# A change to a kernel

A Trainium2 kernel in Tile. Each change is traced through the code before it is run; then its result is given, and at the end why.

## The inputs

From the reference program:

~~~python
D_MODEL = 1024
BATCH = 1
SEQ = 2048
DEPTH = 1
CTX_LEN = 256
GRID_W = 64
N_HEADS = 8
HEAD_DIM = 64
D_ATT = N_HEADS * HEAD_DIM
WIN_ROWS_MAX = 8
WIN_COLS = 16
D_CONV = 512
CONV_WIDTH = 31
N_GROUPS = 4
EXPERTS_PER_GROUP = 8
N_EXPERTS = N_GROUPS * EXPERTS_PER_GROUP
TOP_K_IN_GROUP = 2
D_EXPERT = 512
MOE_BLOCK = 128
NORM_EPS = 1e-6
NEG_INF = -1e30
Q0 = 0
K0 = Q0 + D_ATT
V0 = K0 + D_ATT
GLU0 = V0 + D_ATT
GA0 = GLU0 + 2 * D_CONV
GB0 = GA0 + D_MODEL
D_IN = GB0 + D_MODEL
kernel_name = "hybrid_natten_conformer_hmoe_dit"
_drawn_inputs = setup_inputs
def setup_inputs(seed: int = 0) -> dict:
    key = jax.random.key(seed)
    ks = jax.random.split(key, 25)
    L, D = DEPTH, D_MODEL
    def nrm(k, shape, s):
        return jax.random.normal(k, shape, jnp.float32) * s
    return {
        "x": nrm(ks[0], (BATCH, SEQ, D), 1.0),
        "c": nrm(ks[1], (BATCH, D), 1.0),
        "ctx": nrm(ks[2], (BATCH, CTX_LEN, D), 1.0),
        "c_ctx": nrm(ks[3], (D,), 1.0),
        "w_mod": nrm(ks[4], (L, D, 6 * D), 0.5 * D ** -0.5),
        "b_mod": nrm(ks[5], (L, 6 * D), 0.01),
        "norm_mix": 1.0 + nrm(ks[6], (L, D), 0.02),
        "w_in": nrm(ks[7], (L, D, D_IN), D ** -0.5),
        "rpb": nrm(ks[8], (L, N_HEADS, 2 * WIN_ROWS_MAX - 1, 2 * WIN_COLS - 1), 0.1),
        "w_att_out": nrm(ks[9], (L, D_ATT, D), D_ATT ** -0.5),
        "conv_w": nrm(ks[10], (L, CONV_WIDTH, D_CONV), CONV_WIDTH ** -0.5),
        "conv_b": nrm(ks[11], (L, D_CONV), 0.01),
        "conv_ln_g": 1.0 + nrm(ks[12], (L, D_CONV), 0.02),
        "conv_ln_b": nrm(ks[13], (L, D_CONV), 0.01),
        "w_conv_out": nrm(ks[14], (L, D_CONV, D), D_CONV ** -0.5),
        "w_o": nrm(ks[15], (L, D, D), D ** -0.5),
        "norm_ffn": 1.0 + nrm(ks[16], (L, D), 0.02),
        "w_router_group": nrm(ks[17], (L, D, N_GROUPS), D ** -0.5),
        "b_router_group": nrm(ks[18], (L, N_GROUPS), 0.01),
        "w_router_expert": nrm(ks[19], (L, D, N_EXPERTS), D ** -0.5),
        "b_router_expert": nrm(ks[20], (L, N_EXPERTS), 0.01),
        "w_exp_gate": nrm(ks[21], (L, N_EXPERTS, D, D_EXPERT), D ** -0.5),
        "w_exp_up": nrm(ks[22], (L, N_EXPERTS, D, D_EXPERT), D ** -0.5),
        "w_exp_down": nrm(ks[23], (L, N_EXPERTS, D_EXPERT, D), D_EXPERT ** -0.5),
        "final_norm": 1.0 + nrm(ks[24], (D,), 0.02),
    }
def setup_inputs(seed=0):
    import zlib
    import numpy as np
    out = dict(_drawn_inputs(seed))
    spreads = {}
    factors = {'ctx': 3.399,
     'b_mod': 5.087,
     'norm_mix': 8.0,
     'rpb': 8.0,
     'conv_b': 8.0,
     'conv_ln_g': 8.0,
     'conv_ln_b': 8.0,
     'norm_ffn': 4.938,
     'b_router_group': 8.0,
     'b_router_expert': 8.0,
     'final_norm': 2.852}
    for name, (base, spread) in spreads.items():
        noise = np.random.default_rng([zlib.crc32(name.encode()), seed]).standard_normal(out[name].shape)
        drawn = base * np.exp(spread * noise) if base else spread * noise
        out[name] = __import__('jax').numpy.asarray(drawn.astype(out[name].dtype))
    for name, factor in factors.items():
        out[name] = (out[name] * factor).astype(out[name].dtype)
    return out
~~~

## The kernel

This version passes the check below. Parts that the changes do not touch are left out, as marked.

~~~python
from contextlib import ExitStack
import concourse.bass as bass
import concourse.tile as tile
from concourse import mybir
F32 = mybir.dt.float32
F32R = mybir.dt.float32r
BF16 = mybir.dt.bfloat16
I32 = mybir.dt.int32
AF = mybir.ActivationFunctionType
OP = mybir.AluOpType
AX = mybir.AxisListType
PSUM = bass.MemoryType.PSUM
DRAM = bass.MemoryType.DRAM
S, D, CTX = 2048, 1024, 256
H, HD = 8, 64
NE, DE = 32, 512
NCH, CW = 4, 512
CT, NT = 256, 2
SK = S + CTX
TAPS = 31
EPS = 1e-6
BIG = 1e30
def _f(ap):
    return ap.bitcast(F32)
class Net:
    def __init__(self, ctx, tc, I, out, scratch):
        self.ctx, self.tc, self.nc = ctx, tc, tc.nc
        self.I, self.out, self.scratch = I, out, scratch
        nc = tc.nc
        self.V, self.A, self.P, self.T, self.SY = nc.vector, nc.scalar, nc.gpsimd, nc.tensor, nc.sync
    def split(self, hi, lo, src):
        self.A.activation(out=hi, in_=src, func=AF.Copy)
        self.V.tensor_tensor(out=lo, in0=src, in1=_f(hi), op=OP.subtract)
    def rstd(self, pool, ss, n, scale):
        V = self.V
        a = pool.tile([128, n], F32, name="rs_a")
        V.tensor_scalar(out=a, in0=ss, scalar1=scale, scalar2=EPS, op0=OP.mult, op1=OP.add)
        r = pool.tile([128, n], F32, name="rs_r")
        self.A.activation(out=r, in_=a, func=AF.Sqrt)
        y = pool.tile([128, n], F32, name="rs_y")
        V.reciprocal(out=y, in_=r)
        V.tensor_tensor(out=r, in0=y, in1=y, op=OP.mult)
        V.tensor_tensor(out=r, in0=r, in1=a, op=OP.mult)
        V.tensor_scalar(out=r, in0=r, scalar1=-0.5, scalar2=1.5, op0=OP.mult, op1=OP.add)
        V.tensor_tensor(out=y, in0=y, in1=r, op=OP.mult)
        return y
    def constants(self):
        ctx, tc, V, P, SY, I = self.ctx, self.tc, self.V, self.P, self.SY, self.I
        cp = self.cp = ctx.enter_context(tc.tile_pool(name="const", bufs=1))
        diff = cp.tile([128, 128], F32, name="diff")
        P.iota(diff, pattern=[[1, 128]], base=0, channel_multiplier=-1, allow_small_or_imprecise_dtypes=True)
        self.ident = cp.tile([128, 128], F32, name="ident")
        V.tensor_scalar(out=self.ident, in0=diff, scalar1=0.0, scalar2=None, op0=OP.is_equal)
        self.tri = cp.tile([128, 128], BF16, name="tri")
        V.tensor_scalar(out=self.tri, in0=diff, scalar1=0.0, scalar2=None, op0=OP.is_gt)
        self.ones = cp.tile([128, 128], BF16, name="ones")
        V.memset(self.ones, 1.0)
        self.mod = cp.tile([128, 48], F32, name="mod")
        self.modc = cp.tile([128, 16], F32, name="modc")
        self.small = {}
        for n, w in (("norm_mix", 8), ("norm_ffn", 8), ("conv_b", 4), ("conv_ln_g", 4), ("conv_ln_b", 4),
                     ("b_mod", 48)):
            t = cp.tile([128, w], F32, name=n)
            self.nc.scalar.dma_start(out=t, in_=I[n])
            self.small[n] = t
        t = cp.tile([128, 4, TAPS], F32, name="conv_w")
        self.nc.scalar.dma_start(out=t, in_=I["conv_w"])
        self.small["conv_w"] = t
    def mod_tiles(self, pool, jkp, js, scb, with_ctx):
        V, A, P, SY, I = self.V, self.A, self.P, self.SY, self.I
        for j in js:
            w = pool.tile([128, D], F32, name="wmod", bufs=4)
            SY.dma_start(out=w, in_=I["w_mod_t"][j])
            scr = jkp.tile([128, D], F32, name="junk")
            V.scalar_tensor_tensor(out=scr, in0=w, scalar=1.0, in1=scb[:, 0, :], op0=OP.mult, op1=OP.mult,
                                   accum_out=self.mod[:, j:j + 1])
            if with_ctx:
                pr = pool.tile([128, D], F32, name="mprod", bufs=2)
                P.tensor_tensor(out=pr, in0=w, in1=scb[:, 1, :], op=OP.mult)
                A.activation(out=pr, in_=pr, func=AF.Copy, accum_out=self.modc[:, j:j + 1])
    def stage_a(self):
        ctx, tc, nc = self.ctx, self.tc, self.nc
        V, A, P, T, SY, I = self.V, self.A, self.P, self.T, self.SY, self.I
# ... lines 84 to 91 left out
        tpp = st.enter_context(tc.tile_pool(name="tp", bufs=2, space=PSUM))
        pjp = st.enter_context(tc.tile_pool(name="pj", bufs=4, space=PSUM))
        jkp = s3.enter_context(tc.tile_pool(name="jk", bufs=1, space=PSUM))
        xp = s3.enter_context(tc.tile_pool(name="x", bufs=2, side="right"))
        mod, modc, small, ident = self.mod, self.modc, self.small, self.ident
        with tc.tile_pool(name="mod", bufs=1) as mp:
            scb = mp.tile([128, 2, D], F32, name="scb")
            SY.dma_start(out=scb, in_=bass.AP(tensor=I["cc"].tensor, offset=I["cc"].offset,
                                              ap=[[0, 128], [D, 2], [1, D]]))
            A.activation(out=scb, in_=scb, func=AF.Silu)
            self.mod_tiles(mp, jkp, list(range(8, 16)) + list(range(8)), scb, True)
        hp = st.enter_context(tc.tile_pool(name="h", bufs=1))
        hTh, hTl = [], []
        for c in range(NCH):
            hTh.append(hp.tile([128, 8, CW], F32R, name=f"hTh{c}"))
            hTl.append(hp.tile([128, 8, CW], F32R, name=f"hTl{c}"))
        wp = st.enter_context(tc.tile_pool(name="w", bufs=2))
        s2 = ExitStack()
        op = s2.enter_context(tc.tile_pool(name="o", bufs=2))
        cxp = s3.enter_context(tc.tile_pool(name="hc", bufs=1, side="right"))
        hTh.append(cxp.tile([128, 8, CTX], F32R, name="hTh4"))
        hTl.append(cxp.tile([128, 8, CTX], F32R, name="hTl4"))
        AB = {}
        def ab(key, m):
            bm = small["b_mod"]
            a = self.cp.tile([128, 8], F32, name="a1" + key)
            b = self.cp.tile([128, 8], F32, name="b1" + key)
            V.tensor_tensor(out=a, in0=m[:, 8:16], in1=bm[:, 8:16], op=OP.add)
            V.scalar_tensor_tensor(out=a, in0=a, scalar=1.0, in1=small["norm_mix"], op0=OP.add, op1=OP.mult)
            V.tensor_tensor(out=b, in0=m[:, 0:8], in1=bm[:, 0:8], op=OP.add)
            AB[key] = a, b
        def load_chunk(c):
            src, nt, key = (I["x"], 4, "x") if c < NCH else (I["ctx"], 2, "c")
            base = c * 4 if c < NCH else 0
            ss = xp.tile([128, 4], F32, name="ss")
            xs = []
            for t in range(nt):
                x = xp.tile([128, D], F32, name="xt", bufs=4)
                nc.scalar.dma_start(out=x, in_=src[(base + t) * 128:(base + t + 1) * 128, :])
                j = jkp.tile([128, D], F32, name="junk")
                A.activation(out=j, in_=x, func=AF.Square, accum_out=ss[:, t:t + 1])
                xs.append(x)
            return xs, ss, nt, key
        def norm_chunk(c, loaded):
            xs, ss, nt, key = loaded
            a1, b1 = AB[key]
            r = self.rstd(xp, ss[:, :nt], nt, 1.0 / D)
            for t in range(nt):
                V.tensor_scalar(out=xs[t], in0=xs[t], scalar1=r[:, t:t + 1], scalar2=None, op0=OP.mult)
            w = nt * 128
            for k in range(8):
                p = tpp.tile([128, CW], F32, name="tp")
                for t in range(nt):
                    T.transpose(p[:, t * 128:(t + 1) * 128], xs[t][:, k * 128:(k + 1) * 128], ident)
                f = xp.tile([128, CW], F32, name="hf")
                A.activation(out=f[:, :w], in_=p[:, :w], func=AF.Identity, scale=a1[:, k:k + 1], bias=b1[:, k:k + 1])
                V.tensor_copy(out=hTh[c][:, k, :], in_=f[:, :w])
                V.tensor_tensor(out=hTl[c][:, k, :], in0=f[:, :w], in1=_f(hTh[c][:, k, :]), op=OP.subtract)
        def load_w(m):
            f = wp.tile([128, 8, 128], F32, name="wf")
            SY.dma_start(out=f, in_=I["w_in"][m])
            h = wp.tile([128, 8, 128], F32R, name="wh")
            l = wp.tile([128, 8, 128], F32R, name="wl")
            self.split(h, l, f)
            return h, l
        def project(w, c):
            n = CW if c < NCH else CTX
            p = pjp.tile([128, CW], F32, name="pj")
            for k in range(8):
                T.matmul(p[:, :n], w[0][:, k, :], hTh[c][:, k, :], start=(k == 0), stop=False)
                T.matmul(p[:, :n], w[0][:, k, :], hTl[c][:, k, :], start=False, stop=False)
                T.matmul(p[:, :n], w[1][:, k, :], hTh[c][:, k, :], start=False, stop=(k == 7))
            return p[:, :n], n
        def do_qk(dst, i, w, c, scale):
            p, n = project(w, c)
            h = op.tile([128, CW], F32R, name="oh")
            l = op.tile([128, CW], F32R, name="ol")
            if scale == 1.0:
                self.split(h[:, :n], l[:, :n], p)
            else:
                A.activation(out=h[:, :n], in_=p, func=AF.Copy, scale=scale)
                V.scalar_tensor_tensor(out=l[:, :n], in0=p, scalar=scale, in1=_f(h[:, :n]), op0=OP.mult, op1=OP.subtract)
            SY.dma_start(out=dst[0, i, :, c * CW:c * CW + n], in_=_f(h[:, :n]))
            SY.dma_start(out=dst[1, i, :, c * CW:c * CW + n], in_=_f(l[:, :n]))
        def do_v(i, w, c):
            p, n = project(w, c)
            nt = n // 128
            f = xp.tile([128, CW], F32, name="hf")
            A.activation(out=f[:, :n], in_=p, func=AF.Copy)
            q = tpp.tile([128, CW], F32, name="tp")
            for t in range(nt):
                T.transpose(q[:, t * 128:(t + 1) * 128], f[:, t * 128:(t + 1) * 128], ident)
            o = xp.tile([128, 4, 2, 128], F32R, name="vs")
# ... lines 185 to 189 left out
        def pop(n):
            for _ in range(n):
                if filler:
                    filler.pop(0)()
        def conv_block(i, u):
            acc = up.tile([128, S], F32, name="cacc")
            cw = small["conv_w"]
            def tap(t):
                if t == 0:
                    V.tensor_scalar(out=acc, in0=u[:, 0:S], scalar1=cw[:, i, 0:1], scalar2=small["conv_b"][:, i:i + 1],
                                    op0=OP.mult, op1=OP.add)
                else:
                    V.scalar_tensor_tensor(out=acc, in0=u[:, t:t + S], scalar=cw[:, i, t:t + 1], in1=acc,
                                           op0=OP.mult, op1=OP.add)
                if t == TAPS - 1:
                    SY.dma_start(out=self.y_s[i], in_=acc)
            for t in range(TAPS):
                filler.append(lambda t=t: tap(t))
        def do_glu(i, u, wa, wg, c):
            pa, n = project(wa, c)
            pg, _ = project(wg, c)
            g = up.tile([128, CW], F32, name="sg")
            A.activation(out=g, in_=pg, func=AF.Sigmoid)
            V.tensor_tensor(out=u[:, 15 + c * CW:15 + (c + 1) * CW], in0=pa, in1=g, op=OP.mult)
        def do_gate(dst, i, w, c):
            p, n = project(w, c)
            g = up.tile([128, CW], F32, name="sg")
            A.activation(out=g, in_=p, func=AF.Sigmoid)
            SY.dma_start(out=dst[i, :, c * CW:(c + 1) * CW], in_=g)
# ... lines 219 to 238 left out
        up = st.enter_context(tc.tile_pool(name="u", bufs=2, side="right"))
        for i in range(4):
            u = up.tile([128, S + 30], F32, name="u")
# ... lines 242 to 265 left out
    def load_split(self, pool, stage, src, n, name):
        r = []
        for k in range(n):
            f = stage.tile([128, D], F32, name="wstage", bufs=2)
            self.SY.dma_start(out=f, in_=src[:, k, :])
            h = pool.tile([128, D], F32R, name=f"{name}h{k}", bufs=1)
            l = pool.tile([128, D], F32R, name=f"{name}l{k}", bufs=1)
            self.split(h, l, f)
            r.append((h, l))
        return r
    def stage_conv(self):
        ctx, tc, nc = self.ctx, self.tc, self.nc
        V, A, P, T, SY, I = self.V, self.A, self.P, self.T, self.SY, self.I
        self.ycg_s = self.scratch("ycg_s", [8, 128, S], F32)
        ident, small = self.ident, self.small
        with ExitStack() as st:
            wp = st.enter_context(tc.tile_pool(name="cw", bufs=1))
            p = st.enter_context(tc.tile_pool(name="cv", bufs=2))
            sp = st.enter_context(tc.tile_pool(name="csp", bufs=4, space=PSUM))
            tp = st.enter_context(tc.tile_pool(name="ctp", bufs=2, space=PSUM))
            pp = st.enter_context(tc.tile_pool(name="cpp", bufs=2, space=PSUM))
            w = self.load_split(wp, p, I["w_conv"], 4, "wc")
            Z = {}
            def prepare(c):
                y = p.tile([128, 4, CW], F32, name="yt")
                SY.dma_start(out=y, in_=self.y_s[:, :, c * CW:(c + 1) * CW].rearrange("i p n -> p i n"))
                mv = p.tile([128, 4, 2], F32, name="mv")
                ps = []
                for t in range(4):
                    q = sp.tile([128, CW], F32, name="cs")
                    for i in range(4):
                        T.transpose(q[:, i * 128:(i + 1) * 128], y[:, i, t * 128:(t + 1) * 128], ident)
                    b = p.tile([128, 6], F32, name="bn")
# ... lines 299 to 303 left out
                for t in range(4):
                    x = p.tile([128, CW], F32, name="cx", bufs=6)
# ... lines 306 to 308 left out
                zh = p.tile([128, 4, CW], F32R, name="zh")
                zl = p.tile([128, 4, CW], F32R, name="zl")
                for i in range(4):
                    q = tp.tile([128, CW], F32, name="ct")
                    for t in range(4):
                        T.transpose(q[:, t * 128:(t + 1) * 128], xs[t][:, i * 128:(i + 1) * 128], ident)
                    z = p.tile([128, CW], F32, name="z")
# ... lines 316 to 321 left out
            for c in range(NCH):
# ... lines 323 to 325 left out
                for m in range(8):
                    g = p.tile([128, CW], F32, name="cg", bufs=4)
                    nc.scalar.dma_start(out=g, in_=self.gb_s[m, :, c * CW:(c + 1) * CW])
                    q = pp.tile([128, CW], F32, name="co")
# ... lines 330 to 336 left out
    def bias_source(self):
        V, SY, I = self.V, self.SY, self.I
        pd = self.scratch("pd", [H, 15, 128], F32)
        with self.tc.tile_pool(name="bs", bufs=1, side="right") as p:
            r = p.tile([120, 31], F32, name="rp")
            SY.dma_start(out=r, in_=I["rpb"])
            t = p.tile([120, 128], F32, name="rpad")
# ... lines 344 to 351 left out
    def stage_attention(self, ap):
        ctx, tc, nc = self.ctx, self.tc, self.nc
        V, A, P, T, SY, I = self.V, self.A, self.P, self.T, self.SY, self.I
        ident = self.ident
        att = self.att = ap.tile([128, 4, S], F32, name="att")
        with ExitStack() as st:
            hp = st.enter_context(tc.tile_pool(name="ah", bufs=2))
            kp = st.enter_context(tc.tile_pool(name="ak", bufs=1))
            wp = st.enter_context(tc.tile_pool(name="aw", bufs=2))
            sp = st.enter_context(tc.tile_pool(name="as", bufs=2, space=PSUM))
            tp = st.enter_context(tc.tile_pool(name="at", bufs=2, space=PSUM))
            op = st.enter_context(tc.tile_pool(name="ao", bufs=2, space=PSUM))
            ck = kp.tile([128, 64], F32, name="ck")
            P.iota(ck, pattern=[[1, 64]], base=0, channel_multiplier=0, allow_small_or_imprecise_dtypes=True)
            cs = kp.tile([128, 1], F32, name="cs")
# ... lines 367 to 370 left out
            cm = kp.tile([128, 64], F32, name="cm")
            c2 = kp.tile([128, 64], F32, name="c2")
# ... lines 373 to 376 left out
            rm = kp.tile([128, 9], F32, name="rm")
# ... lines 378 to 380 left out
            NP, NPT = 3, 2
            Ps = [kp.tile([128, 7, 128], F32, name=f"P{i}") for i in range(NP)]
            for t in Ps:
                V.memset(t, 0.0)
            PTs = [(kp.tile([128, 8, 256], F32R, name=f"PTh{i}"), kp.tile([128, 8, 256], F32R, name=f"PTl{i}"))
# ... lines 386 to 390 left out
            HS = {}
            def load_head(h):
                b, r = h // 2, (h % 2) * 64
                q = hp.tile([128, S], F32R, name="q")
                kk = hp.tile([128, SK], F32R, name="kk")
                kl = hp.tile([64, SK], F32R, name="kl")
                v = hp.tile([128, SK // 128, 128], F32R, name="v")
# ... lines 398 to 403 left out
                E = hp.tile([128, 14, 64], F32, name="E")
# ... lines 405 to 410 left out
                W = hp.tile([128, 9, 64], F32, name="W")
# ... lines 412 to 415 left out
            def qk(n):
                h, j = divmod(n, 16)
                if j == 0:
                    if h == 0:
                        load_head(0)
                    den[h] = wp.tile([128, 16, 2], F32, name="den", bufs=3)
# ... lines 422 to 425 left out
                s = sp.tile([128, 2, 512], F32, name="s")
# ... lines 427 to 434 left out
                mc = wp.tile([128, 2], F32, name="mc", bufs=4)
                V.tensor_reduce(out=mc[:, 0:1], in_=sf[:, 0:256], op=OP.min, axis=AX.X)
                sb = wp.tile([128, 576], F32, name="sb", bufs=2)
# ... lines 438 to 444 left out
            def trans(n):
# ... lines 446 to 454 left out
                for blocks, i in (([2, 3, 4, 5], b0), (second, i0)):
                    m = len(blocks)
                    t = tp.tile([128, 4, 128], F32, name="t")
# ... lines 458 to 460 left out
            def pv(g):
# ... lines 462 to 469 left out
                o = op.tile([128, 256], F32, name="o")
# ... lines 471 to 478 left out
                w = wp.tile([64, 256], F32, name="ot")
                A.activation(out=w, in_=o[64:128], func=AF.Copy)
                V.tensor_tensor(out=att[r:r + 64, h // 2, gg * 256:(gg + 1) * 256], in0=o[0:64], in1=w, op=OP.add)
            def normalise(b):
                rd = wp.tile([128, 16, 2], F32, name="rd")
# ... lines 484 to 487 left out
                for c in range(NCH):
                    t = tp.tile([128, 4, 128], F32, name="t")
                    rx = wp.tile([128, 4, 2, 64], F32, name="rx")
# ... lines 491 to 495 left out
            N = H * 16
# ... lines 497 to 508 left out
    def mod_rest(self):
        V, A, P, T, SY, I = self.V, self.A, self.P, self.T, self.SY, self.I
        nc, tc, mod, small = self.nc, self.tc, self.mod, self.small
        self.rows = self.scratch("rows", [4, D], F32)
        with ExitStack() as st:
            p = st.enter_context(tc.tile_pool(name="mr", bufs=1))
            scb = p.tile([128, D], F32, name="scb2")
            SY.dma_start(out=scb, in_=I["cc"][0:1, :].to_broadcast([128, D]))
            A.activation(out=scb, in_=scb, func=AF.Silu)
            scr = p.tile([128, D], F32, name="mscr")
            for j in range(16, 48):
                w = p.tile([128, D], F32, name="wmod", bufs=2)
# ... lines 521 to 524 left out
            v4 = p.tile([128, 4, 8], F32, name="v4")
# ... lines 526 to 531 left out
    def stage_out(self):
        ctx, tc, nc = self.ctx, self.tc, self.nc
        V, A, P, T, SY, I = self.V, self.A, self.P, self.T, self.SY, self.I
        sc, ident, att = self.scratch, self.ident, self.att
        self.acc_s = sc("acc_s", [S + 128, D], F32)
        self.h2_s = sc("h2_s", [S + 128, D], F32)
        self.tab_s = sc("tab_s", [S * NE, 2], F32)
        cp = self.cp
        base = self.base = cp.tile([128, NE], F32, name="base")
        V.memset(base, 0.0)
        with ExitStack() as st:
            wp = st.enter_context(tc.tile_pool(name="ow", bufs=1))
            with tc.tile_pool(name="ostage", bufs=2, side="right") as sp:
                wa = self.load_split(wp, sp, I["w_att"], 4, "wa")
                wo = self.load_split(wp, sp, I["w_o"], 8, "wo")
                wrf = sp.tile([128, 8, 36], F32, name="wrf", bufs=1)
                SY.dma_start(out=wrf, in_=I["w_r"])
                wr = wp.tile([128, 8, 72], F32R, name="wr")
                self.split(wr[:, :, 0:36], wr[:, :, 36:72], wrf)
            p = st.enter_context(tc.tile_pool(name="ot", bufs=2, side="right"))
            rp = st.enter_context(tc.tile_pool(name="rt", bufs=2, side="right"))
            tp = st.enter_context(tc.tile_pool(name="otp", bufs=2, space=PSUM))
            pp = st.enter_context(tc.tile_pool(name="opp", bufs=4, space=PSUM))
            lp = st.enter_context(tc.tile_pool(name="olp", bufs=1, space=PSUM))
            br = wp.tile([128, 36], F32, name="br")
            SY.dma_start(out=br, in_=I["b_r"].to_broadcast([128, 36]))
            rows = []
            for r in range(3):
                t = wp.tile([128, D], F32, name=f"row{r}")
# ... lines 561 to 563 left out
            it = wp.tile([128, NE, 2], F32, name="it")
# ... lines 565 to 568 left out
            z = p.tile([128, D], F32, name="xn", bufs=3)
# ... lines 570 to 572 left out
            d4 = wp.tile([128, 4], F32, name="d4")
            P.iota(d4, pattern=[[-1, 4]], base=4, channel_multiplier=0, allow_small_or_imprecise_dtypes=True)
            d32 = wp.tile([128, NE], F32, name="d32")
            P.iota(d32, pattern=[[-1, NE]], base=NE, channel_multiplier=0, allow_small_or_imprecise_dtypes=True)
            tok = wp.tile([128, 16], F32, name="tok")
# ... lines 578 to 581 left out
            def merge(c):
                cs = slice(c * CT, (c + 1) * CT)
                ah = p.tile([128, 4, CT], F32R, name="ah", bufs=1)
                al = p.tile([128, 4, CT], F32R, name="al", bufs=1)
                for b in range(4):
                    self.split(ah[:, b, :], al[:, b, :], att[:, b, cs])
                mh = p.tile([128, 8, CT], F32R, name="mh", bufs=1)
                ml = p.tile([128, 8, CT], F32R, name="ml", bufs=1)
                for m in range(8):
                    g = p.tile([128, CT], F32, name="ga", bufs=2)
                    y = p.tile([128, CT], F32, name="yc", bufs=2)
                    nc.scalar.dma_start(out=g, in_=self.ga_s[m, :, cs])
                    nc.scalar.dma_start(out=y, in_=self.ycg_s[m, :, cs])
                    q = pp.tile([128, CW], F32, name="pp")[:, :CT]
# ... lines 596 to 604 left out
            def tokens(c, t, mh, ml):
                r0 = (c * NT + t) * 128
                ts = slice(t * 128, (t + 1) * 128)
                x = p.tile([128, D], F32, name="xo", bufs=2)
                nc.scalar.dma_start(out=x, in_=I["x"][r0:r0 + 128, :])
                xm = p.tile([128, D], F32, name="xm", bufs=1)
                for half in range(2):
                    hs = slice(half * CW, (half + 1) * CW)
                    q = pp.tile([128, CW], F32, name="pp")
# ... lines 614 to 620 left out
                ss = rp.tile([128, 1], F32, name="ss")
                A.activation(out=xm, in_=x, func=AF.Square, accum_out=ss)
                r = self.rstd(rp, ss, 1, 1.0 / D)
                h = p.tile([128, D], F32, name="xn", bufs=3)
                V.scalar_tensor_tensor(out=h, in0=x, scalar=r, in1=a2r, op0=OP.mult, op1=OP.mult)
                P.tensor_tensor(out=h, in0=h, in1=b2r, op=OP.add)
                SY.dma_start(out=self.h2_s[r0:r0 + 128, :], in_=h)
                return h
            def logits(hs):
                lg = lp.tile([128, CT], F32, name="lg")
                for k in range(8):
                    q = tp.tile([128, CT], F32, name="tp")
                    for t in range(NT):
                        T.transpose(q[:, t * 128:(t + 1) * 128], hs[t][:, k * 128:(k + 1) * 128], ident)
                    hh = p.tile([128, CT], F32R, name="h2h")
                    hl = p.tile([128, CT], F32R, name="h2l")
                    self.split(hh, hl, q)
                    if k < 7:
                        T.matmul(lg[:72], wr[:, k, :], hh, start=(k == 0), stop=False)
                        T.matmul(lg[:36], wr[:, k, 0:36], hl, start=False, stop=False)
                    else:
                        T.matmul(lg[:36], wr[:, k, 0:36], hl, start=False, stop=False)
                        T.matmul(lg[:72], wr[:, k, :], hh, start=False, stop=True)
                f = p.tile([72, CT], F32, name="lgf", bufs=1)
                A.activation(out=f, in_=lg[:72], func=AF.Copy)
                q = tp.tile([128, CT], F32, name="tp")
                q4 = q[:, 0:72 * NT].rearrange("p (t e) -> p t e", t=NT)
                for t in range(NT):
                    T.transpose(q4[:, t, :], f[:, t * 128:(t + 1) * 128], ident[:72, :72])
                l = rp.tile([128, NT, 36], F32, name="l")
                V.tensor_tensor(out=l, in0=q4[:, :, 36:72], in1=M4(br, 36), op=OP.add)
                V.tensor_tensor(out=l, in0=q4[:, :, 0:36], in1=l, op=OP.add)
                return l
            def first_max(x, n, dn, nm):
                mx = rp.tile([128, NT], F32, name=nm + "m")
                V.tensor_reduce(out=mx, in_=x, op=OP.max, axis=AX.X)
                o = rp.tile([128, NT, n], F32, name=nm + "o")
                V.tensor_tensor(out=o, in0=x, in1=B4(mx, n), op=OP.is_equal)
                V.tensor_tensor(out=o, in0=o, in1=M4(dn, n), op=OP.mult)
                i = rp.tile([128, NT], F32, name=nm + "i")
                V.tensor_reduce(out=i, in_=o, op=OP.max, axis=AX.X)
                V.tensor_tensor(out=o, in0=M4(dn, n), in1=B4(i, n), op=OP.is_equal)
                return o, mx, i
            def route(c, l):
                gl, el = l[:, :, 0:4], l[:, :, 4:36]
                og, gm, _ = first_max(gl, 4, d4, "g")
                e4 = rp.tile([128, NT, 4], F32, name="e4")
                V.tensor_tensor(out=e4, in0=gl, in1=B4(gm, 4), op=OP.subtract)
                A.activation(out=e4, in_=e4, func=AF.Exp)
                w = rp.tile([128, NT, 2], F32, name="w")
                pg = rp.tile([128, NT], F32, name="pg")
                V.tensor_reduce(out=pg, in_=e4, op=OP.add, axis=AX.X)
                V.reciprocal(out=pg, in_=pg)
                V.tensor_scalar(out=og, in0=og, scalar1=BIG, scalar2=-BIG, op0=OP.mult, op1=OP.add)
                em = rp.tile([128, NT, NE], F32, name="em")
                V.tensor_tensor(out=em.rearrange("p t (g e) -> p t g e", g=4),
                                in0=el.rearrange("p t (g e) -> p t g e", g=4),
                                in1=og[:, :, :, None].to_broadcast([128, NT, 4, 8]), op=OP.add)
                o1, v1, i1 = first_max(em, NE, d32, "a")
                V.scalar_tensor_tensor(out=em, in0=o1, scalar=-3 * BIG, in1=em, op0=OP.mult, op1=OP.add)
                o2, v2, i2 = first_max(em, NE, d32, "b")
                ex = rp.tile([128, NT], F32, name="ex")
                V.tensor_tensor(out=ex, in0=v2, in1=v1, op=OP.subtract)
                A.activation(out=ex, in_=ex, func=AF.Exp)
                r = rp.tile([128, NT], F32, name="r")
                V.tensor_scalar(out=r, in0=ex, scalar1=1.0, scalar2=None, op0=OP.add)
                V.reciprocal(out=r, in_=r)
                src = rp.tile([128, NT, 2, 2], F32, name="src")
                V.tensor_copy(out=src[:, :, :, 0], in_=B4(tok[:, c * NT:(c + 1) * NT], 2))
                V.tensor_tensor(out=src[:, :, 0, 1], in0=r, in1=pg, op=OP.mult)
                V.tensor_tensor(out=src[:, :, 1, 1], in0=src[:, :, 0, 1], in1=ex, op=OP.mult)
                m = rp.tile([128, NT, NE], BF16, name="m")
                V.tensor_tensor(out=m, in0=o1, in1=o2, op=OP.add)
                q = tp.tile([128, CT], F32, name="tp")
                qp, qb = q[:, 0:NE * NT].rearrange("p (t e) -> p t e", t=NT), q[:, 128:128 + NE]
                for t in range(NT):
                    for u in range(t):
                        T.matmul(qp[:, t, :], self.ones, m[:, u, :], start=(u == 0), stop=False)
                    T.matmul(qp[:, t, :], self.tri, m[:, t, :], start=(t == 0), stop=True)
                for t in range(NT):
                    T.matmul(qb, self.ones, m[:, t, :], start=(t == 0), stop=(t == NT - 1))
                pb = rp.tile([128, NT, NE], F32, name="pb")
                V.tensor_tensor(out=pb, in0=qp, in1=M4(base, NE), op=OP.add)
                V.tensor_tensor(out=base, in0=qb, in1=base, op=OP.add)
                ad = rp.tile([128, NT, 2], F32, name="ad")
                for k, (o, i) in enumerate(((o1, i1), (o2, i2))):
                    V.tensor_tensor(out=o, in0=o, in1=pb, op=OP.mult)
                    V.tensor_reduce(out=ad[:, :, k], in_=o, op=OP.add, axis=AX.X)
                    V.tensor_scalar(out=ad[:, :, k], in0=ad[:, :, k], scalar1=float(NE), scalar2=float(NE), op0=OP.mult,
                                    op1=OP.add)
                    V.tensor_tensor(out=ad[:, :, k], in0=ad[:, :, k], in1=i, op=OP.subtract)
                ix = rp.tile([128, NT, 2], I32, name="ix")
                V.tensor_copy(out=ix, in_=ad)
                for t in range(NT):
                    for k in range(2):
                        d = P.indirect_dma_start(
                            out=self.tab_s[:, :], out_offset=bass.IndirectOffsetOnAxis(ap=ix[:, t, k:k + 1], axis=0),
                            in_=src[:, t, k, :], in_offset=None)
                        for o in scat:
                            tc.declare_no_dep(d.ins, o.ins, reason="every assignment has its own slot")
                        scat.append(d)
            for c in range(S // CT):
                mh, ml = merge(c)
                hs = [tokens(c, t, mh, ml) for t in range(NT)]
                route(c, logits(hs))
    def stage_moe(self):
        ctx, tc, nc = self.ctx, self.tc, self.nc
        V, A, P, T, SY, I = self.V, self.A, self.P, self.T, self.SY, self.I
        ident = self.ident
        IO = bass.IndirectOffsetOnAxis
        with ExitStack() as st:
            cp = st.enter_context(tc.tile_pool(name="mc", bufs=1))
            wp = st.enter_context(tc.tile_pool(name="mw", bufs=1))
            sp = st.enter_context(tc.tile_pool(name="ms", bufs=1))
            p = st.enter_context(tc.tile_pool(name="mt", bufs=2))
            tp = st.enter_context(tc.tile_pool(name="mtp", bufs=2, space=PSUM))
            gp = st.enter_context(tc.tile_pool(name="mgp", bufs=2, space=PSUM))
            yp = st.enter_context(tc.tile_pool(name="myp", bufs=1, space=PSUM))
            cnt = cp.tile([1, NE], I32, name="cnt")
            V.tensor_copy(out=cnt, in_=self.base[0:1, :])
            V.tensor_scalar(out=cnt, in0=cnt, scalar1=127, scalar2=None, op0=OP.add)
            V.tensor_scalar(out=cnt, in0=cnt, scalar1=7, scalar2=None, op0=OP.arith_shift_right)
            g2r = cp.tile([128, D], F32, name="g2r")
            SY.dma_start(out=g2r, in_=self.rows[3:4, :].to_broadcast([128, D]))
            slot = cp.tile([128, 2, NE, 2], F32, name="slot")
            SY.dma_start(out=slot, in_=self.tab_s[0:2 * 128 * NE, :].rearrange("(b p e) c -> p b e c", b=2, p=128))
            ids = cp.tile([128, 2, NE], I32, name="ids")
            V.tensor_copy(out=ids, in_=slot[:, :, :, 0])
            _, nblk = nc.values_load_multi_w_load_instructions(
                cnt, min_val=0, max_val=S // 128,
                skip_runtime_bounds_check_because="an expert has at most one slot per token")
            pah = cp.tile([128, 4, 128], F32R, name="pah")
            pal = cp.tile([128, 4, 128], F32R, name="pal")
            pid = cp.tile([128, 1], I32, name="pid")
            pgw = cp.tile([128, 1], F32, name="pgw")
            WG, WD = {}, {}
            def load_expert(e):
                for d, src, n, tag, bufs in ((WG, I["w_gu"], 8, "g", 11), (WD, I["w_d"], 4, "d", 6)):
                    d[e] = []
                    for k in range(n):
                        f = sp.tile([128, D], F32, name="ws", bufs=5)
                        SY.dma_start(out=f, in_=src[e, k])
                        h = wp.tile([128, D], F32R, name="wh" + tag, bufs=bufs)
                        l = wp.tile([128, D], F32R, name="wl" + tag, bufs=bufs)
                        A.activation(out=h, in_=f, func=AF.Copy)
                        eng = P if (tag, k) in (("g", 3), ("d", 1)) else V
                        eng.tensor_tensor(out=l, in0=f, in1=_f(h), op=OP.subtract)
                        d[e].append((h, l))
            def gather(idx):
                x = p.tile([128, D], F32, name="xg")
                P.indirect_dma_start(out=x, out_offset=None, in_=self.h2_s[:, :], in_offset=IO(ap=idx, axis=0))
                return x
            def gate_up(e, x):
                xh = p.tile([128, 8, 128], F32R, name="xh")
                xl = p.tile([128, 8, 128], F32R, name="xl")
                for b in range(2):
                    t = tp.tile([128, 4, 128], F32, name="t")
                    for k in range(4):
                        T.transpose(t[:, k, :], x[:, (b * 4 + k) * 128:(b * 4 + k + 1) * 128], ident)
                    self.split(xh[:, b * 4:b * 4 + 4, :], xl[:, b * 4:b * 4 + 4, :], t)
                g = gp.tile([128, DE], F32, name="g")
                u = gp.tile([128, DE], F32, name="u")
                for k in range(8):
                    h, l = WG[e][k]
                    for o, c in ((g, slice(0, DE)), (u, slice(DE, 2 * DE))):
                        T.matmul(o, xh[:, k, :], h[:, c], start=(k == 0), stop=False)
                        T.matmul(o, xh[:, k, :], l[:, c], start=False, stop=False)
                        T.matmul(o, xl[:, k, :], h[:, c], start=False, stop=(k == 7))
                s = p.tile([128, DE], F32, name="s")
                A.activation(out=s, in_=g, func=AF.Silu)
                V.tensor_tensor(out=s, in0=s, in1=u, op=OP.mult)
                return s
            def down(e):
                y = p.tile([128, D], F32, name="y", bufs=1)
                qs = [yp.tile([128, CW], F32, name=f"y{half}") for half in range(2)]
                for k in range(4):
                    h, l = WD[e][k]
                    for half, q in enumerate(qs):
                        c = slice(half * CW, (half + 1) * CW)
                        T.matmul(q, pah[:, k, :], h[:, c], start=(k == 0), stop=False)
                        T.matmul(q, pah[:, k, :], l[:, c], start=False, stop=False)
                        T.matmul(q, pal[:, k, :], h[:, c], start=False, stop=(k == 3))
                for half, q in enumerate(qs):
                    c = slice(half * CW, (half + 1) * CW)
                    V.scalar_tensor_tensor(out=y[:, c], in0=q, scalar=pgw, in1=g2r[:, c], op0=OP.mult, op1=OP.mult)
                P.indirect_dma_start(out=self.acc_s[:, :], out_offset=IO(ap=pid[:, :1], axis=0), in_=y, in_offset=None,
                                     compute_op=OP.add)
            def pend(s, idx, w):
                t = tp.tile([128, 4, 128], F32, name="t")
                for k in range(4):
                    T.transpose(t[:, k, :], s[:, k * 128:(k + 1) * 128], ident)
                self.split(pah, pal, t)
                V.tensor_copy(out=pid, in_=idx)
                V.tensor_copy(out=pgw, in_=w)
            load_expert(0)
            for e in range(NE):
                x = gather(ids[:, 0, e:e + 1])
                s = gate_up(e, x)
                if e + 1 < NE:
                    load_expert(e + 1)
                if e:
                    down(e - 1)
                pend(s, ids[:, 0, e:e + 1], slot[:, 0, e, 1:2])
                with tc.If(nblk[e] > 1):
                    x = gather(ids[:, 1, e:e + 1])
                    s = gate_up(e, x)
                    down(e)
                    pend(s, ids[:, 1, e:e + 1], slot[:, 1, e, 1:2])
                    with tc.If(nblk[e] > 2):
                        with tc.For_i(2, nblk[e], 1) as b:
                            sl = p.tile([128, 2], F32, name="sl")
                            SY.dma_start(out=sl, in_=self.tab_s.rearrange("(p e) c -> p e c", e=NE)[bass.ds(b * 128, 128), e, :])
                            si = p.tile([128, 1], I32, name="si")
                            V.tensor_copy(out=si, in_=sl[:, 0:1])
                            x = gather(si[:, 0:1])
                            s = gate_up(e, x)
                            down(e)
                            pend(s, si, sl[:, 1:2])
            down(NE - 1)
    def stage_end(self):
        tc, nc = self.tc, self.nc
        V, A, SY, I = self.V, self.A, self.SY, self.I
        with tc.tile_pool(name="fin", bufs=4) as p:
            fn = p.tile([128, D], F32, name="fn", bufs=1)
            SY.dma_start(out=fn, in_=I["final_norm"].to_broadcast([128, D]))
            for t in range(S // 128):
                x = p.tile([128, D], F32, name="fx", bufs=6)
                (SY if t % 2 else nc.scalar).dma_start(out=x, in_=self.acc_s[t * 128:(t + 1) * 128, :])
                j = p.tile([128, D], F32, name="fj")
                ss = p.tile([128, 1], F32, name="fs")
                A.activation(out=j, in_=x, func=AF.Square, accum_out=ss)
                r = self.rstd(p, ss, 1, 1.0 / D)
                V.scalar_tensor_tensor(out=j, in0=x, scalar=r, in1=fn, op0=OP.mult, op1=OP.mult)
                SY.dma_start(out=self.out[t * 128:(t + 1) * 128, :], in_=j)
_INS = ["x", "ctx", "cc", "w_mod_t", "b_mod", "norm_mix", "w_in", "rpb", "w_att", "conv_w", "conv_b", "conv_ln_g",
        "conv_ln_b", "w_conv", "w_o", "norm_ffn", "w_r", "b_r", "w_gu", "w_d", "final_norm"]
def _layout(np, i):
    a = {k: np.asarray(v) for k, v in i.items()}
# ... lines 859 to 874 left out
    for n in ("conv_b", "conv_ln_g", "conv_ln_b"):
        o[n] = col(a[n][0], 4)
    o["w_r"] = kp(np.concatenate([a["w_router_group"][0], a["w_router_expert"][0]], axis=1), 8)
    o["b_r"] = np.concatenate([a["b_router_group"][0], a["b_router_expert"][0]])[None]
    gu = np.stack([a["w_exp_gate"][0], a["w_exp_up"][0]], axis=2)
    o["w_gu"] = gu.reshape(NE, 8, 128, 2 * DE)
    o["w_d"] = a["w_exp_down"][0].reshape(NE, 4, 128, D)
    o["final_norm"] = a["final_norm"].reshape(1, D)
    return o
def build(tc, I, out, scratch=None, stop=None):
    with ExitStack() as ctx:
        if scratch is None:
            dp = ctx.enter_context(tc.tile_pool(name="dram", bufs=1, space=DRAM))
            scratch = lambda n, s, d: dp.tile(s, d, name=n)
# ... lines 889 to 891 left out
        if stop == "a":
            return
        net.bias_source()
        net.stage_conv()
        if stop == "conv":
            return
        with tc.tile_pool(name="att", bufs=1, side="right") as ap:
            net.stage_attention(ap)
            if stop == "att":
                d = scratch("att_s", [128, 4, S], F32)
                tc.nc.sync.dma_start(out=d, in_=net.att)
                return
            net.mod_rest()
            net.stage_out()
        if stop == "out":
            d = scratch("base_s", [128, NE], F32)
            tc.nc.sync.dma_start(out=d, in_=net.base)
            return
        net.stage_moe()
        net.stage_end()
def kernel(**inputs):
# ... lines 913 to 915 left out
    laid = _layout(np, inputs)
    nc = bacc.Bacc("TRN2", target_bir_lowering=False, num_devices=1)
    arrays, I = {}, {}
    for n in _INS:
        v = np.ascontiguousarray(laid[n])
        arrays[f"in_{n}_dram"] = v
        I[n] = nc.dram_tensor(f"in_{n}_dram", v.shape, mybir.dt.from_np(v.dtype), kind="ExternalInput").ap()
    out = nc.dram_tensor("out_0_dram", (S, D), F32, kind="ExternalOutput").ap()
    with tile.TileContext(nc) as tc:
        build(tc, I, out)
    r = run_bass_kernel_spmd(nc, [arrays], core_ids=[0])
    return r.results[0]["out_0_dram"].reshape(1, S, D)
~~~

## The check

Each version is built for the chip and then run in the instruction-level simulator with its race detector on. The run must end, and the outputs must be finite and agree with the reference within bounds. A version can fail by a data race, a semaphore race, a deadlock, NaN or inf, wrong values, a read of memory that it has not written, or a refusal by the build. The simulator fills memory that was never written with NaN and refuses most reads of bytes that still belong to an earlier tile. Tile gives a tile its slot at its first write; tiles of one tag take their slots in the order in which the code first writes them, while other ready work may be reordered; a deadlock over slots is found when the kernel is built. The race detector takes semaphore waits and drains, with what follows from them, as order. Queue order serves between TensorE's matmuls and transposes, except in the row-tile case below; on another engine it does not order a compute instruction's write after an earlier compute instruction's read, whatever the distance. It also counts as data races, when nothing orders them, two engines on one PSUM bank and 32-partition quadrant, reads included; two matmuls from different row tiles of one tiling mode into one bank and quadrant; and two Pool instructions in which different Q7 cores both read or both write the same 16 partitions, the cores being counted from each operand's start partition. A wait on an engine's compute instruction covers its earlier compute instructions. Most reads of SBUF or PSUM bytes last written under another tensor's name are refused, padding included.

## Change 1, to the kernel above

~~~diff
--- before.py
+++ after.py
@@ -16,6 +16,7 @@
 NE, DE = 32, 512
 NCH, CW = 4, 512
 CT, NT = 256, 2
+GB, DB = 11, 6
 SK = S + CTX
 TAPS = 31
 EPS = 1e-6
@@ -751,33 +752,51 @@
                 skip_runtime_bounds_check_because="an expert has at most one slot per token")
             pah = cp.tile([128, 4, 128], F32R, name="pah")
             pal = cp.tile([128, 4, 128], F32R, name="pal")
+            ps = cp.tile([128, DE], F32, name="ps")
+            nid = cp.tile([128, 1], I32, name="nid")
+            ngw = cp.tile([128, 1], F32, name="ngw")
             pid = cp.tile([128, 1], I32, name="pid")
             pgw = cp.tile([128, 1], F32, name="pgw")
+            x1 = cp.tile([128, D], F32, name="x1")
+            V.memset(x1, 0.0)
             WG, WD = {}, {}
-            def load_expert(e):
-                for d, src, n, tag, bufs in ((WG, I["w_gu"], 8, "g", 11), (WD, I["w_d"], 4, "d", 6)):
-                    d[e] = []
-                    for k in range(n):
-                        f = sp.tile([128, D], F32, name="ws", bufs=5)
-                        SY.dma_start(out=f, in_=src[e, k])
-                        h = wp.tile([128, D], F32R, name="wh" + tag, bufs=bufs)
-                        l = wp.tile([128, D], F32R, name="wl" + tag, bufs=bufs)
-                        A.activation(out=h, in_=f, func=AF.Copy)
-                        eng = P if (tag, k) in (("g", 3), ("d", 1)) else V
-                        eng.tensor_tensor(out=l, in0=f, in1=_f(h), op=OP.subtract)
-                        d[e].append((h, l))
-            def gather(idx):
+            def load(d, e, ks):
+                src, tag, bufs = (I["w_gu"], "g", GB) if d is WG else (I["w_d"], "d", DB)
+                for k in ks:
+                    f = sp.tile([128, D], F32, name="ws", bufs=5)
+                    SY.dma_start(out=f, in_=src[e, k])
+                    h = wp.tile([128, D], F32R, name="wh" + tag, bufs=bufs)
+                    l = wp.tile([128, D], F32R, name="wl" + tag, bufs=bufs)
+                    A.activation(out=h, in_=f, func=AF.Copy)
+                    eng = P if (tag, k) in (("g", 4), ("d", 1)) else V
+                    eng.tensor_tensor(out=l, in0=f, in1=_f(h), op=OP.subtract)
+                    d.setdefault(e, []).append((h, l))
+            def gather(idx, x=None):
+                if x is not None:
+                    P.indirect_dma_start(out=x, out_offset=None, in_=self.h2_s[:, :], in_offset=IO(ap=idx, axis=0),
+                                         bounds_check=S - 1, oob_is_err=False)
+                    return x
                 x = p.tile([128, D], F32, name="xg")
                 P.indirect_dma_start(out=x, out_offset=None, in_=self.h2_s[:, :], in_offset=IO(ap=idx, axis=0))
                 return x
-            def gate_up(e, x):
-                xh = p.tile([128, 8, 128], F32R, name="xh")
-                xl = p.tile([128, 8, 128], F32R, name="xl")
+            def rows_t(x, tag=""):
+                xh = p.tile([128, 8, 128], F32R, name="xh" + tag, bufs=1)
+                xl = p.tile([128, 8, 128], F32R, name="xl" + tag, bufs=1)
                 for b in range(2):
                     t = tp.tile([128, 4, 128], F32, name="t")
                     for k in range(4):
                         T.transpose(t[:, k, :], x[:, (b * 4 + k) * 128:(b * 4 + k + 1) * 128], ident)
                     self.split(xh[:, b * 4:b * 4 + 4, :], xl[:, b * 4:b * 4 + 4, :], t)
+                return xh, xl
+            def pend_t():
+                t = tp.tile([128, 4, 128], F32, name="t")
+                for k in range(4):
+                    T.transpose(t[:, k, :], ps[:, k * 128:(k + 1) * 128], ident)
+                self.split(pah, pal, t)
+                V.tensor_copy(out=pid, in_=nid)
+                V.tensor_copy(out=pgw, in_=ngw)
+            def gate_up(e, x, idx, w, mid=None):
+                xh, xl = x
                 g = gp.tile([128, DE], F32, name="g")
                 u = gp.tile([128, DE], F32, name="u")
                 for k in range(8):
@@ -786,10 +805,13 @@
                         T.matmul(o, xh[:, k, :], h[:, c], start=(k == 0), stop=False)
                         T.matmul(o, xh[:, k, :], l[:, c], start=False, stop=False)
                         T.matmul(o, xl[:, k, :], h[:, c], start=False, stop=(k == 7))
+                    if k == 1 and mid:
+                        mid()
                 s = p.tile([128, DE], F32, name="s")
                 A.activation(out=s, in_=g, func=AF.Silu)
-                V.tensor_tensor(out=s, in0=s, in1=u, op=OP.mult)
-                return s
+                V.tensor_tensor(out=ps, in0=s, in1=u, op=OP.mult)
+                V.tensor_copy(out=nid, in_=idx)
+                V.tensor_copy(out=ngw, in_=w)
             def down(e):
                 y = p.tile([128, D], F32, name="y", bufs=1)
                 qs = [yp.tile([128, CW], F32, name=f"y{half}") for half in range(2)]
@@ -805,37 +827,37 @@
                     V.scalar_tensor_tensor(out=y[:, c], in0=q, scalar=pgw, in1=g2r[:, c], op0=OP.mult, op1=OP.mult)
                 P.indirect_dma_start(out=self.acc_s[:, :], out_offset=IO(ap=pid[:, :1], axis=0), in_=y, in_offset=None,
                                      compute_op=OP.add)
-            def pend(s, idx, w):
-                t = tp.tile([128, 4, 128], F32, name="t")
-                for k in range(4):
-                    T.transpose(t[:, k, :], s[:, k * 128:(k + 1) * 128], ident)
-                self.split(pah, pal, t)
-                V.tensor_copy(out=pid, in_=idx)
-                V.tensor_copy(out=pgw, in_=w)
-            load_expert(0)
+            x = rows_t(gather(ids[:, 0, 0:1]))
+            load(WG, 0, range(GB - 8))
             for e in range(NE):
-                x = gather(ids[:, 0, e:e + 1])
-                s = gate_up(e, x)
+                load(WG, e, range(GB - 8, 8))
+                load(WD, e, range(0, DB - 4))
+                gather(ids[:, 1, e:e + 1], x1)
+                xn = gather(ids[:, 0, e + 1:e + 2]) if e + 1 < NE else None
+                gate_up(e, x, ids[:, 0, e:e + 1], slot[:, 0, e, 1:2], pend_t if e else None)
                 if e + 1 < NE:
-                    load_expert(e + 1)
+                    load(WG, e + 1, range(GB - 8))
                 if e:
                     down(e - 1)
-                pend(s, ids[:, 0, e:e + 1], slot[:, 0, e, 1:2])
+                load(WD, e, range(DB - 4, 4))
+                if e + 1 < NE:
+                    x = rows_t(xn)
                 with tc.If(nblk[e] > 1):
-                    x = gather(ids[:, 1, e:e + 1])
-                    s = gate_up(e, x)
+                    y = rows_t(x1, "o")
+                    pend_t()
+                    gate_up(e, y, ids[:, 1, e:e + 1], slot[:, 1, e, 1:2])
                     down(e)
-                    pend(s, ids[:, 1, e:e + 1], slot[:, 1, e, 1:2])
                     with tc.If(nblk[e] > 2):
                         with tc.For_i(2, nblk[e], 1) as b:
                             sl = p.tile([128, 2], F32, name="sl")
                             SY.dma_start(out=sl, in_=self.tab_s.rearrange("(p e) c -> p e c", e=NE)[bass.ds(b * 128, 128), e, :])
                             si = p.tile([128, 1], I32, name="si")
                             V.tensor_copy(out=si, in_=sl[:, 0:1])
-                            x = gather(si[:, 0:1])
-                            s = gate_up(e, x)
+                            y = rows_t(gather(si[:, 0:1]), "o")
+                            pend_t()
+                            gate_up(e, y, si, sl[:, 1:2])
                             down(e)
-                            pend(s, si, sl[:, 1:2])
+            pend_t()
             down(NE - 1)
     def stage_end(self):
         tc, nc = self.tc, self.nc
~~~

### Trace

1. The diff, in order.
 - Constants `GB, DB = 11, 6`: the old `bufs` values, now named.
 - Constant-pool tiles: `ps` [128,512] F32, `nid`, `ngw`, `x1` [128,1024] F32, with `V.memset(x1, 0.0)`.
 - `load_expert` becomes `load(d, e, ks)`: tags `ws`, `whg`/`wlg`, `whd`/`wld`. The Pool subtract moves from g3 to g4.
 - `gather` gains a destination, with `bounds_check=S - 1, oob_is_err=False`.
 - `rows_t`: tags `xh`, `xl`, `xho`, `xlo`, one buffer each, through PSUM tag `t`.
 - `pend_t`: reads `ps`, `nid`, `ngw`; writes `pah`, `pal`, `pid`, `pgw`.
 - `gate_up`: calls `mid` after k=1 and ends by writing `ps`, `nid`, `ngw`.
 - Main loop: new order of loads, gathers, transposes and pending work.

2. SBUF space in bytes per partition.
 - Const pool: diff and ident 1024, tri and ones 512, mod 192, modc 64, the small tiles about 384, conv_w about 512, four a1/b1 tiles 128, base 128. About 2,950.
 - Pool `mc`: cnt 128, g2r 4096, slot 512, ids 256, pah and pal 4096, ps 2048, x1 4096, four scalars at 32 each 128. Sum 15,360.
 - Pool `mw`: 11·2·4096 + 6·2·4096 = 139,264.
 - Pool `ms`: 5·4096 = 20,480.
 - Pool `mt`: xg 8192, four row tiles 16,384, s 4096, y 4096, sl and si about 128. Sum 32,896.
 - Total: about 210,950. The Trainium skill's SBUF page gives about 208 KiB usable, 212,992. Roughly 2,000 bytes remain. The attention pool closed before `stage_moe`. The fit is tight, yet the printed tiles fit.

3. PSUM. `mtp` holds 2 banks, `mgp` has g and u twice for 4, `myp` has y0 and y1 for 2. That makes 8 of 8, unchanged, since `t` keeps its tag and size.

4. Do the `whg` slots cycle without a deadlock? Number the tiles 8e+k, with 11 slots.
 - Before the loop tiles 0..2 are written. At e=0 tiles 3..7 follow, then 8..10 for expert 1: 11 live.
 - At e=1, tiles 11..15 need 0..4, last read by `gate_up(0)` and by expert 0's If. Both stand earlier in the code.
 - Then 16..18 need 5..7, likewise earlier.
 - In general, WG(e,3..7) take the slots of WG(e-1,0..4), and WG(e+1,0..2) those of WG(e-1,5..7).
 - At e=31 the last prefetch is skipped.
 Every release precedes the demand.

5. The `whd` slots, 6 in number, tiles 4e+k. WD(e,0..1) need tiles 4e-6 and 4e-5, which are WD(e-2,2..3), released by `down(e-2)` in iteration e-1. WD(e,2..3) need WD(e-1,0..1); `down(e-1)` is written just before `load(WD, e, range(DB - 4, 4))`. At e=1: 0..3 live, 4..5 fit, `down(0)` runs, then 6..7 take slots 0..1. All four WD[e] tiles exist before the If whose `down(e)` reads them. `setdefault(...).append` keeps k order, as the ranges ascend. No cycle appears.

6. Is each pending block sent once, with its own expert?
 - e=0, one block: `gate_up(0)` leaves `ps`. At e=1 `mid` runs `pend_t`, then `down(0)` uses WD[0].
 - e=0, two blocks: inside the If, `pend_t` takes block 0 before `gate_up` overwrites `ps`; `down(0)` adds block 0; block 1 stays in `ps` for e=1.
 - Three or more: each For trip repeats `pend_t`, `gate_up`, `down(e)` and carries one block on.
 - End: `pend_t()` and `down(NE - 1)`.
 `nid` and `ngw` move with `ps`, and are copied to `pid` and `pgw` before being overwritten. The sequence is right for every block count.

7. Does `mid` disturb the open sums in g and u? Its transposes write a `t` tile, in another bank, while the k=2 matmuls later use `start=False`. The Trainium skill's PSUM page confines a clearing write to its own bank and quadrants, so the g and u bits survive. The transposes wait only on `ps` from the previous `gate_up` and on a `t` slot released by a split, neither of which needs a later matmul.

8. Row tiles with one buffer. `x = rows_t(xn)` rewrites `xh` after `gate_up(e, x, ...)` has been traced; it is written before the If and read in the next iteration. The If uses `xho`/`xlo`, so the held `xh` does not block it. In the For, `xho` is rewritten after its prior `gate_up` readers. `xg` has two slots; `xn` is consumed by `rows_t` before any For gather, so no live `xg` is starved.

9. `x1`: who writes its bytes before a read? `V.memset` writes all of it under that name, then the gather overwrites rows with index at most 2047. A skipped row keeps zeros or an earlier expert's finite row. Is that harmful? A skipped row has index 2048 or more; its product goes in `down` to the same index in `acc_s`, which has S+128 rows, and `stage_end` reads only rows below S. Stale rows reach no output. Reads and writes of `x1` across iterations are tracked by tile, memset against DMA included.

10. Indices of block 1 are now used even where nblk is 1. `slot` and `ids` for both blocks were already loaded and converted unconditionally. The table's initial fill is in left-out lines, so its exact dummy value is not judged. Any index above S-1 is skipped by the bound, and any lower one is a valid row.

11. Ordering around the shared single tiles. `ps` is written by VectorE after TensorE read it in `pend_t`; `pid` is rewritten after the scatter's index read; `pgw` after its use in `down`. All are Tile-tracked tiles with no declared exemption; the only `declare_no_dep` concerns `tab_s` writes. Successive accumulating scatters to `acc_s` still conflict through that tensor and are ordered on completion.

12. Operand legality. The g4 subtract on Pool takes SBUF operands only. `ps` takes s from SBUF and u from PSUM, one PSUM input. `nid` copies int32 to int32 and `ngw` fp32 to fp32. The Pool operands all start at partition 0, so cores keep to their own partitions.

13. Weighing: slots, banks, block order and initial contents close. The riskiest new access is the unconditional bounded gather into `x1`, closed by `V.memset(x1, 0.0)` and by the dummy rows of `acc_s`. What remains is the narrow SBUF margin and the builder's handling of the bounded gather. The forecast is that the version passes.

Verdict before the run: it passes the check (chance of passing: 83 in 100).

### Result

The version passed the check.

## Why change 1 passed

A near version deadlocked:

~~~text
DeadlockException: Deadlock detected!
Tile whg_16100 (needed by I-16102, InstActivation from kernel.py::770) is waiting for a slot of tag 'whg' (without tag= or offset=, a tile's tag is its name) of pool 'mw' (bufs=11); all of that tag's slots are held by whg_15686, whg_15692, whg_15698, whg_15704, whg_15710, whg_15716, whg_15722, whg_15728, whg_15808, whg_15814, whg_15820.
Tile xh_15853 (needed by I-15852, BassTileConditionalBlock from kernel.py::845) is waiting for a slot of tag 'xh' (without tag= or offset=, a tile's tag is its name) of pool 'mt' (bufs=2); only 1 of that tag's slots is held (by xh_15836), but this control-flow block can't start until as many are free as its body uses.
[cut]
~~~

From that version to this one:

~~~diff
--- before.py
+++ after.py
@@ -780,7 +780,7 @@
                 P.indirect_dma_start(out=x, out_offset=None, in_=self.h2_s[:, :], in_offset=IO(ap=idx, axis=0))
                 return x
-            def rows_t(x):
-                xh = p.tile([128, 8, 128], F32R, name="xh")
-                xl = p.tile([128, 8, 128], F32R, name="xl")
+            def rows_t(x, tag=""):
+                xh = p.tile([128, 8, 128], F32R, name="xh" + tag, bufs=1)
+                xl = p.tile([128, 8, 128], F32R, name="xl" + tag, bufs=1)
                 for b in range(2):
                     t = tp.tile([128, 4, 128], F32, name="t")
@@ -844,5 +844,5 @@
                     x = rows_t(xn)
                 with tc.If(nblk[e] > 1):
-                    y = rows_t(x1)
+                    y = rows_t(x1, "o")
                     pend_t()
                     gate_up(e, y, ids[:, 1, e:e + 1], slot[:, 1, e, 1:2])
@@ -854,5 +854,5 @@
                             si = p.tile([128, 1], I32, name="si")
                             V.tensor_copy(out=si, in_=sl[:, 0:1])
-                            y = rows_t(gather(si[:, 0:1]))
+                            y = rows_t(gather(si[:, 0:1]), "o")
                             pend_t()
                             gate_up(e, y, si, sl[:, 1:2])
~~~

The place most likely to break is the transposed input held across the conditional. `x = rows_t(xn)` is written before `tc.If(nblk[e] > 1)`, and its reader, the next `gate_up`, comes after it.

The deciding rule comes from the message: a control-flow block "can't start until as many are free as its body uses". In the near version the body's `rows_t(x1)` and `rows_t(gather(si[:, 0:1]))` used tag `xh`, with bufs=2. The message has one slot held by xh_15836, likely the next expert's `x`. One free slot was not enough, so the block could not start.

The other reported wait fits. whg_16100 found all 11 slots held, in id runs of eight and three: likely one expert's full set plus three prefetched tiles. The eight are still needed by the `gate_up` inside the If, and the held `xh` is released only by the later `gate_up`, which likely needs the missing weights. That closes the cycle.

The lines that keep this version right are `name="xh" + tag, bufs=1` and the two `"o"` arguments. For its row tiles the body uses only `xho` and `xlo`, which nothing outside holds. Within the body, the first `gate_up` frees them before the `For_i` uses them again.

The trace in hindsight. The forecast was right. Step 8 decided it: "the If uses `xho`/`xlo`, so the held `xh` does not block it". That is the real risk and the lines that close it, though the rule that a block reserves its body's slots before starting was not stated.

Step 2's "about 384" for the small tiles recounts to 352 with 32-byte padding (32+32+96+192). The total becomes 210,912 and the margin about 1,900 bytes, so the conclusion stands.

The slot arithmetic of steps 4 and 5 recounts correctly. Step 10 left the table's fill unjudged because its lines are left out. The pass settles, for the simulator, the two doubts of step 13: the SBUF margin and the bounded gather. A chip run was not run.

To carry over. When a tile is made to live across a Tile conditional or loop, check whether the body takes slots of the same tag, and count the body's need against what is free while that tile is held.
